# A change to a kernel

A Trainium2 kernel in raw Bass. Each change is traced through the code before it is run; then its result is given, and at the end why.

## The inputs

From the reference program:

~~~python
D_MODEL = 1024
BATCH = 1
SEQ = 128
DEPTH = 2
DEC_BATCH = 1
DEC_SEQ = 256
PAST_LEN = 128
GRID_W = 64
N_HEADS = 4
DK = D_MODEL // 8
DV = D_MODEL // 4
DK_TOT = N_HEADS * DK
DV_TOT = N_HEADS * DV
GATE_RANK = 16
GATE_TAU = 16.0
CHUNK = 64
N_GLA = (DEPTH + 1) // 2
N_MLSTM = DEPTH // 2
GLA_IN = 2 * DK_TOT + 2 * DV_TOT + 2 * GATE_RANK
MLSTM_IN = 2 * DK_TOT + 2 * DV_TOT + 4 * N_HEADS
N_GROUPS = 4
EXPERTS_PER_GROUP = 8
N_EXPERTS = N_GROUPS * EXPERTS_PER_GROUP
D_EXPERT = D_MODEL // 4
TOP_K_IN_GROUP = 2
DN_ALPHA = (2.0 * DEPTH) ** 0.25
DN_BETA = (8.0 * DEPTH) ** -0.25
LN_EPS = 1e-5
kernel_name = "hybrid_gla_mlstm_hmoe_diffusion_step"
F32 = jnp.float32
~~~

The reference program's inputs, by name, type and shape:

~~~text
x_prompt: float32 [1, 128, 1024]
x_sample: float32 [1, 256, 1024]
state_gla_S: float32 [1, 1, 2, 4, 128, 256]
state_mlstm_C: float32 [1, 1, 2, 4, 128, 256]
state_mlstm_n: float32 [1, 1, 2, 4, 128]
state_mlstm_m: float32 [1, 1, 2, 4]
c: float32 [1, 1024]
c_ctx: float32 [1024]
gla_w_in: float32 [1, 1024, 3104]
gla_w_gate: float32 [1, 2, 16, 512]
gla_b_gate: float32 [1, 2, 512]
gla_norm_g: float32 [1, 1024]
gla_w_out: float32 [1, 1024, 1024]
mlstm_w_in: float32 [1, 1024, 3088]
mlstm_b_gates: float32 [1, 4, 4]
mlstm_norm_g: float32 [1, 1024]
mlstm_w_out: float32 [1, 1024, 1024]
adaln_w: float32 [2, 1024, 6144]
adaln_b: float32 [2, 6144]
ln_g: float32 [2, 2, 1024]
ln_b: float32 [2, 2, 1024]
moe_w_group: float32 [2, 1024, 4]
moe_b_group: float32 [2, 4]
moe_w_expert: float32 [2, 1024, 32]
moe_b_expert: float32 [2, 32]
moe_w_gate: float32 [2, 32, 1024, 256]
moe_w_up: float32 [2, 32, 1024, 256]
moe_w_down: float32 [2, 32, 256, 1024]
~~~

## The kernel

This version passes the check below. Parts that the changes do not touch are left out, as marked.

~~~python
from contextlib import ExitStack
import numpy as np
import concourse.bass as bass
from concourse import mybir
F32 = mybir.dt.float32
BF16 = mybir.dt.bfloat16
I32 = mybir.dt.int32
ALU = mybir.AluOpType
ACT = mybir.ActivationFunctionType
AX = mybir.AxisListType.X
P = 128
D = 1024
KD = D // P
DEPTH = 2
N_CTX, N_LAT = 128, 256
N = N_CTX + N_LAT
NT = N // P
GRID_W = 64
H = 4
DK, DV = 128, 256
MV = DV // P
RANK = 16
TAU = 16.0
CH = 64
NCH = N // CH
NGRP, EPG = 4, 8
NE = NGRP * EPG
DE = 256
FE = DE // P
EPS = 1e-5
ALPHA = (2.0 * DEPTH) ** 0.25
CAP = 64
NS = 2 * N
NSP = NS + CAP
MAXJ = N // CAP - 1
MAXL = (NS - 1) // CAP // 2 * 2 + 2
SC = NS // P
G = 2
PIECE = 2048
CT = 4
MODN = PIECE // CT
MROUNDS = 6 * D // PIECE
BIG = 3.0e38
STREAMS = ((0, 0, N_CTX), (1, N_CTX, N))
G_MOD, G_HEAD, G_OUT, G_EXP = MROUNDS * KD // 3, H, 2, NE
ORDER = []
# ... lines 47 to 53 left out
GROUP = {what: n for n, what in enumerate(ORDER)}
EXP_AT = [GROUP["exp", l, 0] for l in range(DEPTH)]
N_GROUPS = [EXP_AT[l] + NE for l in range(DEPTH)]
MOD_BANK = {(0, 0): 2, (0, 1): 3, (0, 2): 4, (1, 0): 2, (1, 1): 3, (1, 2): 6}
AFTER = ((0, 3), (1, 0), (1, 3))
OUT_W = (256, 128, 128)
OUT_CHUNKS = [(j, c) for j in range(3) for c in range(OUT_W[j] // P)]
OUT_BANK = {2: 6, 3: 7, 4: 2}
N_STATES = 10
CHAIN = {(1, 0): (2, 3, 4, 5), (1, 1): (5, 4, 3, 2), (0, 0): (0, 1), (0, 1): (1, 0)}
def chain_steps(dirs):
    out = []
    for s in range(4):
        for lat, d in CHAIN:
            if d in dirs and s < len(CHAIN[lat, d]):
                out.append((lat, d, s, CHAIN[lat, d][s], (not lat) or s < 3))
    return out
def state_places(l):
    past, out = {}, []
    for dirs in (((0, 1),) if l == 0 else ((0,), (1,))):
        for lat, d, s, n, more in chain_steps(dirs):
            if more:
                out.append((6 + n % 2, past.get(n % 2)))
                past[n % 2] = len(out) - 1
    return out
def is_neg(v):
    return isinstance(v, int) and v < 0
def backbone_step(nc, A, O):
    ctx = ExitStack()
    with ctx:
        def sb(name, shape, dt=F32):
            return ctx.enter_context(nc.sbuf_tensor(name, shape, dt))
        def sem(name):
            return ctx.enter_context(nc.semaphore(name))
        bank = [ctx.enter_context(nc.psum_tensor(f"bank{i}", [P, 512], F32)) for i in range(8)]
        ring = sb("ring", [P, G, 3, PIECE])
# ... lines 90 to 110 left out
        ident = sb("ident", [P, P])
# ... lines 112 to 126 left out
        REGION = 22656
        region = sb("region", [P, REGION])
        taken = {"mix": 0, "moe": 0}
        def part(stage, *dims):
            size = int(np.prod(dims))
            a = taken[stage]
            taken[stage] += size
            assert taken[stage] <= REGION, (stage, taken)
            v = region[:, a:a + size]
            if len(dims) == 2:
                v = v.rearrange("p (a b) -> p a b", a=dims[0])
            if len(dims) == 3:
                v = v.rearrange("p (a b c) -> p a b c", a=dims[0], b=dims[1])
            if len(dims) == 4:
                v = v.rearrange("p (a b c d) -> p a b c d", a=dims[0], b=dims[1], c=dims[2])
            return v
# ... lines 143 to 180 left out
        mfin = sb("mfin", [H, 2])
        xg = part("moe", KD, NSP)
        yg = part("moe", KD, NSP)
        htok = part("moe", NT, D)
        cw = part("moe", SC, N)
        ysl = region[:, 0:SC * D].rearrange("p (a b) -> p a b", a=SC)
        sel = region[:, KD * NSP:KD * NSP + NT * NS].rearrange("p (a b) -> p a b", a=NT)
        pw = zT[:, 0:6, :].rearrange("p a b -> p (a b)").rearrange("p (a b) -> p a b", a=NT)
        htw = hT[:, 0:2, :].rearrange("p a b -> p (a b)")
        sg = part("moe", DE)
        hid = part("moe", DE)
        hidT = part("moe", FE, G * CAP)
        xs = part("moe", KD, G * CAP)
        lgt = part("moe", NT, NGRP + NE)
        R = {n: sb("r_" + n, [P, NT]) for n in ("gmax", "gpm", "gsum", "gw", "m1", "m2", "pm", "dd", "den", "w1", "w2", "s1", "s2")}
        gsc = sb("gsc", [P, NT, NGRP])
        goh = sb("goh", [P, NT, NGRP])
        e4 = part("moe", NT, NGRP, EPG)
        es = part("moe", NT, EPG)
        esc = part("moe", NT, EPG)
        eoh = part("moe", 2, NT, EPG)
        o12 = part("moe", 2, NT, NE)
        mb = sb("mb", [P, NT, NE], BF16)
        cnt = sb("cnt", [P, NE])
        cums = sb("cums", [P, NE])
        offs = sb("offs", [P, NE])
        slt = part("moe", NT, NE)
        offi = sb("offi", [1, NE], I32)
        xrow = [hT[0:1, 2 + i, 0:MAXJ * NE].rearrange("p (a b) -> p a b", a=MAXJ) for i in range(4)]
        xone = hT[0:1, 6, 0:MAXJ * NE]
        xlist = sb("xlist", [1, 2 * MAXL + 1])
        xlisti = sb("xlisti", [1, 2 * MAXL + 1], I32)
        evens = sb("evens", [1, MAXL // 2])
        S = {n: sem(n) for n in (
            "small_in", "c_in", "x_in", "state_in", "consts", "sc_zero", "silu_c", "mod_sb", "mod_cols", "z_norm", "y_ready", "mod_ready", "h_ready",
            "pj_ready", "pj_free", "gates_in", "logit_sb", "gate_sp", "gate_d", "e_ready",
            "scaled", "kt_ready", "kt_sb", "sc_ready", "am_ready", "num_ready", "num_sb", "ds_ready",
            "state_ready", "mean_ready", "cent", "sq_ready", "var_ready", "std_ready", "o_ready", "den_free", "num_cp",
            "fin_state", "yscaled", "z_ready", "lmean", "lcent", "lsq", "lvar", "lstd",
            "rt_ready", "rt_done", "gexp_in", "gexp", "assign", "ranks", "slots", "lists", "pw_ready", "xg_ready",
            "cw_ready", "xs_ready", "gu_ready", "sg_ready", "hid_ready", "ht_ready", "ht_sb", "dn_ready", "ya_done", "yd_done", "ysl_ready",
            "rows_ready", "rows_sb", "exp_in", "exp_out", "colps", "colsb", "y_out", "m_out", "fin_m",
            "dve_step", "act_step", "pool_step", "heads_done", "wgt_in", "wgate_in", "ring_back")}
        out_state = [sem(f"out_state{b}") for b in range(2)]
        used = [sem(f"used{j}") for j in range(3)]
        landed = [[sem(f"landed{u}_{j}") for j in range(3)] for u in range(G)]
        X = [{n: sem(f"x{n}{l}") for n in ("land", "xs", "gu", "sg", "hid", "ht", "hts", "dn", "ya", "yd")} for l in range(DEPTH)]
        SMALL = [(modb[:, :, :], A["modb"]), (lng[:, :, :], A["lng"]), (lnb[:, :, :], A["lnb"]),
                 (hng[:, :, :], A["hng"]), (posr[:, :, :], A["posr"]), (posc[:, :, :], A["posc"]),
                 (wglr[:, :, :], A["wglr"]), (bgate[:, :], A["bgate"]), (wrt[:, :, :, :], A["wrt"]), (brt[:, :, :], A["brt"]),
                 (n0[:, :], A["n0"]), (m0[:, :], A["m0"]), (bgt[:, :], A["bgt"])]
        N_SMALL = 16 * len(SMALL)
        N_CONST = 18
        PJ_HEAD = 2 + NT + MV
        N_PJ_L0 = 1 + 2 * H + H * PJ_HEAD + KD + 2 * NT + 2 * KD + SC + 2 * SC + KD
        PJ_END = [[1 + 2 * H + PJ_HEAD * (h + 1) for h in range(H)],
# ... lines 237 to 239 left out
        def _(sp):
            sp.dma_start(cT[:, :, :], A["cT"]).then_inc(S["c_in"], 16)
            def load(g, src, widths=(PIECE,) * 3):
                for j in range(3):
                    if g >= G:
                        sp.wait_ge(used[j], g - G + 1)
                    sp.dma_start(ring[:, g % G, j, 0:widths[j]], src(j)).then_inc(landed[g % G][j], 16)
            for g, (what, l, n) in enumerate(ORDER):
                if what == "mod":
                    load(g, lambda j: A["w_mod"][(l * G_MOD + n) * 3 + j])
                    if l == 0 and n == 2:
                        sp.dma_start(xT[:, :, :], A["xT"]).then_inc(S["x_in"], 16)
                    if l == 0 and n == G_MOD - 1:
                        sp.dma_start(st0[:, :, :], A["st_gla"]).then_inc(S["state_in"], 16)
                    continue
                if what == "in":
# ... lines 256 to 265 left out
                if l == 0:
                    sp.wait_ge(S["heads_done"], 1)
                    sp.dma_start(st0[:, :, :], A["st_ml"]).then_inc(S["state_in"], 16)
                assert g0 % G == 0
                p0 = l * NE // G
                def bring(i, u, j):
                    sp.dma_start(ring[:, u, j, :], A["w_moe"][bass.ds((l * NE + G * i + u) * 3 + j, 1)].rearrange("a p n -> p (a n)"))\
                      .then_inc(landed[u][j], 16)
                def up_weights(i):
                    for u in range(G):
                        sp.wait_ge(used[0], G * i + (g0 + u - G + 1))
                        bring(i, u, 0)
                    if isinstance(i, int) and i == 0:
                        sp.wait_ge(used[1], g0)
                    else:
                        sp.wait_ge(S["gu_ready"], i + p0)
                    for u in range(G):
                        bring(i, u, 1)
                def down_weights(i):
                    for u in range(G):
                        if isinstance(i, int) and i == 0:
                            sp.wait_ge(used[2], g0 + u - G + 1)
                        else:
                            sp.wait_ge(S["dn_ready"], G * i + (l * NE + u - G + 1))
                        bring(i, u, 2)
                up_weights(0)
                down_weights(0)
                up_weights(1)
                with sp.Fori(2, NE // G) as i:
                    up_weights(i)
                    down_weights(i - 1)
                down_weights(NE // G - 1)
                sp.wait_ge(S["lists"], l + 1)
                n_ext = sp.value_load(xlisti[0:1, 2 * MAXL:2 * MAXL + 1], min_val=0, max_val=MAXL // 2)
                with sp.If(n_ext > 0):
                    sp.wait_ge(S["gu_ready"], p0 + NE // G)
                    sp.wait_ge(S["dn_ready"], (l + 1) * NE)
                    with sp.Fori(0, n_ext) as i:
                        for u in range(G):
                            e = sp.value_load(xlisti[0:1, bass.ds(i * G + u, 1)], min_val=0, max_val=NE - 1)
                            for j in range(3):
                                sp.dma_start(ring[:, u, j, :],
                                             A["w_moe"][bass.ds((e + l * NE) * 3 + j, 1)].rearrange("a p n -> p (a n)"))\
                                  .then_inc(X[l]["land"], 16)
                        sp.wait_ge(X[l]["dn"], i * G + G)
                        sp.sem_inc(S["ring_back"], 1)
            for k in range(0, KD, 2):
                sp.wait_ge(S["y_ready"], k + 2)
                sp.dma_start(O["y"][:, k:k + 2], xT[:, k:k + 2, :]).then_inc(S["y_out"], 16)
            sp.wait_ge(S["y_out"], 16 * KD // 2)
        @block.gpsimd
        def _(pool):
            steps = [0]
            def own(ins):
                steps[0] += 1
                ins.then_inc(S["pool_step"], 1)
                pool.wait_ge(S["pool_step"], steps[0])
# ... lines 323 to 386 left out
        def _(pe):
            n_pj = [0]
            def pj():
                n = n_pj[0]
                n_pj[0] += 1
                if n >= 2:
                    pe.wait_ge(S["pj_free"], n - 1)
                return bank[n % 2]
            read_pieces = []
            def mm(out, lhsT, rhs, start, stop):
                ins = pe.matmul(out, lhsT, rhs, start=start, stop=stop, skip_group_check=True)
                if read_pieces and start and not stop:
                    ins.then_inc(used[read_pieces.pop()], 1)
                return ins
            n_ds = [0]
            def piece(gg, j):
                pe.wait_ge(landed[gg % G][j], 16 * (gg // G + 1))
                return ring[:, gg % G, j, :]
            def mod_piece(l, i):
                r, k = divmod(i, KD)
                w = piece(GROUP["mod", l, i // 3], i % 3).rearrange("p (c n) -> p c n", c=CT)
                b = bank[MOD_BANK[l, r]]
                for c in range(CT):
                    ins = pe.matmul(b[c * P // CT:(c + 1) * P // CT, :], scT[:, k, :], w[:, c, :],
                                    start=k == 0, stop=k == KD - 1, skip_group_check=True)
                    if c == 0 and read_pieces:
                        ins.then_inc(used[read_pieces.pop()], 1)
                ins.then_inc(used[i % 3], 1)
            def mod_turn(l, r):
                pe.wait_ge(S["mod_sb"], l * MROUNDS + r + 1)
                b = bank[MOD_BANK[l, r]]
                for c in range(MODN // P):
                    ins = pe.transpose(b[:, c * P:(c + 1) * P], modrow[:, c * P:(c + 1) * P], ident[:, :])
                ins.then_inc(S["mod_cols"], 1)
# ... lines 421 to 442 left out
            def project(l, h, n):
                project_half(l, h, 2 * n)
                project_half(l, h, 2 * n + 1)
            def head_mean(l, h):
                n = l * H + h
                pe.wait_ge(S["num_sb"], n + 1)
                for m in range(MV):
                    ins = mm(bank[4][:, 0:N], ones_v[:, :], num[:, m, :], m == 0, m == MV - 1)
                ins.then_inc(S["mean_ready"], 1)
            def head_var(l, h):
                n = l * H + h
                pe.wait_ge(S["sq_ready"], n + 1)
                if n >= 1:
                    pe.wait_ge(S["std_ready"], n)
                for m in range(MV):
                    ins = mm(bank[4][:, 0:N], ones_v[:, :], nsq[:, m, :], m == 0, m == MV - 1)
                ins.then_inc(S["var_ready"], 1)
            def attend_gla(h):
# ... lines 461 to 498 left out
                for x, (lat, d, s, n, more) in enumerate(steps):
# ... lines 500 to 512 left out
                    if more:
# ... lines 514 to 517 left out
                        mm(bank[bk][:, 0:DV], ktok[q, d, n // 2, :], vt[q, b, n // 2, :],
                           True, True).then_inc(S["ds_ready"], 1)
                        n_ds[0] += 1
                        made[lat, d, s] = n_ds[0]
                    if x == len(steps) - 1:
                        ins.then_inc(S["num_ready"], 1)
            def attend_mlstm(h):
# ... lines 525 to 538 left out
                for d in range(2):
                    for r in (wrow, einr, mir):
                        o = pj()
                        mm(o[:, 0:N], rowsel[:, h, :], r[0:H, d, :], True, True).then_inc(S["pj_ready"], 1)
                if h >= 1:
                    head_mean(1, h - 1)
# ... lines 545 to 549 left out
                for d in range(2):
# ... lines 551 to 570 left out
                    for x, (lat, d, s, n, more) in enumerate(steps):
# ... lines 572 to 582 left out
                        if more:
# ... lines 584 to 589 left out
                            mm(bank[bk][:, 0:DV], kw, vt[q, b, n // 2, :],
                               True, True).then_inc(S["ds_ready"], 1)
                            n_ds[0] += 1
                            made[lat, d, s] = n_ds[0]
# ... lines 594 to 596 left out
            def out_products(l, c, heads):
                q, (j, at) = c // len(OUT_CHUNKS), OUT_CHUNKS[c % len(OUT_CHUNKS)]
                w = piece(GROUP["out", l, q], j)[:, 0:OUT_W[j] * KD].rearrange("p (k n) -> p k n", k=KD)
                if 0 in heads:
                    if c in OUT_BANK:
                        n_pj[0] += 1
                        out_banks[c] = bank[OUT_BANK[c]]
                    else:
                        out_banks[c] = pj()
                for k in range(MV * heads[0], MV * heads[-1] + MV):
                    ins = mm(out_banks[c][:, 0:N], w[:, k, at * P:(at + 1) * P], oT[:, k, :], k == 0, k == KD - 1)
                return ins
            def finish_heads(l):
                begun = 0
                pe.wait_ge(S["o_ready"], (l + 1) * H - 1)
                pe.wait_ge(S["state_ready"], N_STATES * H * (l + 1))
                for step in ((head_mean, 1, head_var, 2) if l == 0 else (2, head_mean, 1, head_var, 2)):
                    if isinstance(step, int):
                        for _ in range(step):
                            out_products(l, begun, list(range(H - 1)))
                            begun += 1
                    else:
                        step(l, H - 1)
                return begun
            def out_projection(l, begun):
                pe.wait_ge(S["o_ready"], (l + 1) * H)
                for c in range(KD):
                    j, at = OUT_CHUNKS[c % len(OUT_CHUNKS)]
                    out_products(l, c, [H - 1] if c < begun else list(range(H))).then_inc(S["pj_ready"], 1)
                    if c >= 1:
                        norm_mean(2 * l, c - 1)
                    if at == OUT_W[j] // P - 1:
                        read_pieces.append(j)
            def norm_mean(x, k):
                pe.wait_ge(S["z_ready"], x * KD + k + 1)
                return mm(bank[4][:, 0:N], ones_d[:, :], zT[:, k, :], k == 0, k == KD - 1)
            def layer_norm(x):
                norm_mean(x, KD - 1).then_inc(S["lmean"], 1)
                for k in range(KD):
                    pe.wait_ge(S["lsq"], x * KD + k + 1)
                    ins = mm(bank[5][:, 0:N], ones_d[:, :], hT[:, k, :], k == 0, k == KD - 1)
                ins.then_inc(S["lvar"], 1)
# ... lines 639 to 660 left out
            def gather(l):
# ... lines 662 to 669 left out
                for c in range(SC):
                    b = pj()
                    for t in range(NT):
                        ins = pe.transpose(b[:, t * P:(t + 1) * P], pw[:, t, c * P:(c + 1) * P], ident[:, :])
                    ins.then_inc(S["pj_ready"], 1)
            def up_half(j, sig=None):
                for k in range(j * KD // 2, (j + 1) * KD // 2):
                    for u in range(G):
                        at = (k - j * KD // 2) * 2 * DE
                        ins = pe.matmul(bank[2][u * CAP:(u + 1) * CAP, :], xs[:, k, u * CAP:(u + 1) * CAP],
                                        ring[:, u, j, at:at + 2 * DE], start=k == 0, stop=k == KD - 1, skip_group_check=True)
                        if sig is not None and k == (j + 1) * KD // 2 - 1:
                            ins.then_inc(sig, 1)
                return ins
            def turn_hidden(sig):
                for f in range(FE):
                    ins = pe.transpose(bank[3][:, f * P:(f + 1) * P], hid[:, f * P:(f + 1) * P], ident[:, :])
                ins.then_inc(sig, 1)
            def down(u, sig):
                w = ring[:, u, 2, :].rearrange("p (f n) -> p f n", f=FE)
                for k in range(KD):
                    for f in range(FE):
                        ins = pe.matmul(bank[4 + u][:, k * CAP:(k + 1) * CAP], w[:, f, k * P:(k + 1) * P],
                                        hidT[:, f, u * CAP:(u + 1) * CAP], start=f == 0, stop=f == FE - 1, skip_group_check=True)
                ins.then_inc(sig, 1)
            def experts(l):
                g0 = EXP_AT[l]
                p0 = l * NE // G
                assert not read_pieces
                at = lambda i: i * 16 + 16 * (g0 // G + 1)
                def up_first(i):
                    pe.wait_ge(S["xs_ready"], i + (p0 + 1))
                    if not (isinstance(i, int) and p0 + i == 0):
                        pe.wait_ge(S["hid_ready"], i + p0)
                    for u in range(G):
                        pe.wait_ge(landed[u][0], at(i))
                    up_half(0, used[0])
                def up_second(i):
                    for u in range(G):
                        pe.wait_ge(landed[u][1], at(i))
                    up_half(1).then_inc(S["gu_ready"], 1)
                def turn_step(i):
                    pe.wait_ge(S["hid_ready"], i + (p0 + 1))
                    pe.sem_inc(used[1], G)
                    turn_hidden(S["ht_ready"])
                def down_step(i):
                    pe.wait_ge(S["ht_sb"], i + (p0 + 1))
                    if not (isinstance(i, int) and p0 + i == 0):
                        pe.wait_ge(S["ya_done"], i + p0)
                        pe.wait_ge(S["yd_done"], i + p0)
                    if not (isinstance(i, int) and i == 0):
                        pe.sem_inc(used[2], G)
                    for u in range(G):
                        pe.wait_ge(landed[u][2], at(i))
                        down(u, S["dn_ready"])
                up_first(0)
                up_second(0)
                up_first(1)
                turn_step(0)
                up_second(1)
                down_step(0)
                with pe.Fori(2, NE // G) as i:
                    up_first(i)
                    turn_step(i - 1)
                    up_second(i)
                    down_step(i - 1)
                turn_step(NE // G - 1)
                down_step(NE // G - 1)
                pe.wait_ge(S["ya_done"], p0 + NE // G)
                pe.wait_ge(S["yd_done"], p0 + NE // G)
                pe.sem_inc(used[2], G)
                pe.wait_ge(S["lists"], l + 1)
                n_ext = pe.value_load(xlisti[0:1, 2 * MAXL:2 * MAXL + 1], min_val=0, max_val=MAXL // 2)
                with pe.If(n_ext > 0):
                    with pe.Fori(0, n_ext) as i:
                        pe.wait_ge(X[l]["xs"], i + 1)
                        pe.wait_ge(X[l]["land"], i * 96 + 96)
                        up_half(0)
                        up_half(1).then_inc(X[l]["gu"], 1)
                        pe.wait_ge(X[l]["hid"], i + 1)
                        turn_hidden(X[l]["ht"])
                        pe.wait_ge(X[l]["hts"], i + 1)
                        for u in range(G):
                            down(u, X[l]["dn"])
                        pe.wait_ge(X[l]["ya"], i + 1)
                        pe.wait_ge(X[l]["yd"], i + 1)
            def combine(l):
                pe.wait_ge(S["cw_ready"], l + 1)
                for c in range(SC):
                    for q in range(2):
                        b = pj()
                        for k in range(4):
                            ins = pe.transpose(b[:, k * P:(k + 1) * P], yg[:, 4 * q + k, c * P:(c + 1) * P], ident[:, :])
                        ins.then_inc(S["pj_ready"], 1)
                        if l == 0 and q == 1:
                            mod_piece(1, c)
                if l == 0:
                    for i in range(SC, KD):
                        mod_piece(1, i)
                pe.wait_ge(S["ysl_ready"], l + 1)
                for k in range(KD):
                    b = pj()
# ... lines 772 to 850 left out
        def _(act):
# ... lines 852 to 859 left out
            def own(ins):
                steps[0] += 1
                ins.then_inc(S["act_step"], 1)
                act.wait_ge(S["act_step"], steps[0])
            def pj():
                n_pj[0] += 1
                act.wait_ge(S["pj_ready"], n_pj[0])
                return bank[(n_pj[0] - 1) % 2]
            def free(ins):
                ins.then_inc(S["pj_free"], 1)
# ... lines 870 to 885 left out
            def head_square(l, h):
                act.wait_ge(S["cent"], l * H + h + 1)
                f(nsq[:, :, :], num[:, :, :], ACT.Square).then_inc(S["sq_ready"], 1)
            def head_std(l, h):
                act.wait_ge(S["var_ready"], l * H + h + 1)
                if l * H + h >= 1:
                    act.wait_ge(S["o_ready"], l * H + h)
                f(rs, bank[4][:, 0:N], ACT.Sqrt, bias=epst[:, 0:1]).then_inc(S["std_ready"], 1)
            def attend_gla(h):
                for d in range(2):
                    act.wait_ge(S["kt_ready"], 2 * h + d + 1)
                    if h >= 1:
                        act.wait_ge(S["ds_ready"], N_STATES * h)
                    f(ktok[:, d, :, :], bank[7][:, 0:N], ACT.Copy).then_inc(S["kt_sb"], 1)
                if h >= 1:
                    head_square(0, h - 1)
# ... lines 902 to 912 left out
            def take_sums(h, d):
                act.wait_ge(S["num_ready"], H + 2 * h + d + 1)
                if h >= 1:
                    act.wait_ge(S["o_ready"], H + h)
                for m in range(MV):
                    ins = f((num, nsq)[d][:, m, :], bank[2 + m][:, 0:N], ACT.Copy)
                ins.then_inc(S["num_cp"], 1)
# ... lines 920 to 968 left out
            def scaled_by_gate(l, x, p):
                act.wait_ge(S["mod_ready"], MROUNDS * l + 2 + x % 2)
                for k in range(KD):
                    b = pj()
                    if x % 2 == 0 and k in OUT_BANK:
                        b = bank[OUT_BANK[k]]
                    for s, a, z in STREAMS:
                        ins = f(zT[:, k, a:z], b[:, a:z], ACT.Copy, scale=mod[:, l, p * KD + k, s:s + 1])
                    ins.then_inc(S["pj_free"], 1)
                    act.wait_ge(S["pj_free"], n_pj[0])
                    act.sem_inc(S["yscaled"], 1)
            for l in range(DEPTH):
# ... lines 981 to 1003 left out
                else:
# ... lines 1005 to 1021 left out
                    f(cols[:, :, :], bank[7][:, 0:12 * H], ACT.Copy)
                    f(dec[:, :, :], bank[7][:, 64:64 + 2 * H * NCH], ACT.Copy).then_inc(S["colsb"], 1)
                    act.wait_ge(S["colsb"], 1)
                for h in range(H):
# ... lines 1026 to 1030 left out
                for t in range(NT):
                    for q in range(2):
                        free(f(htok[:, t, q * 512:(q + 1) * 512], pj()[:, :], ACT.Copy))
                act.wait_ge(S["gexp_in"], 2 * l + 1)
                f(gsc[:, :, :], gsc[:, :, :], ACT.Exp).then_inc(S["gexp"], 1)
# ... lines 1036 to 1038 left out
                for q in range(2):
                    for k in range(KD):
                        free(f(xg[:, k, q * N:(q + 1) * N], pj()[:, 0:N], ACT.Copy))
                act.wait_ge(S["pj_free"], n_pj[0])
                act.sem_inc(S["xg_ready"], 1)
                for c in range(SC):
                    free(f(cw[:, c, :], pj()[:, 0:N], ACT.Copy))
                act.wait_ge(S["pj_free"], n_pj[0])
                act.sem_inc(S["cw_ready"], 1)
                e0 = l * NE
                p0 = l * NE // G
                def gate(i):
                    act.wait_ge(S["gu_ready"], i + (p0 + 1))
                    f(sg, bank[2][:, 0:DE], ACT.Silu).then_inc(S["sg_ready"], 1)
                def keep_hidden(i):
                    act.wait_ge(S["ht_ready"], i + (p0 + 1))
                    f(hidT.rearrange("p a b -> p (a b)"), bank[3][:, 0:FE * P], ACT.Copy).then_inc(S["ht_sb"], 1)
                def place(off):
                    return f(yg[:, :, bass.ds(off, CAP)], bank[4][:, :].rearrange("p (k n) -> p k n", k=KD), ACT.Copy)
                def keep_y(i):
                    off = act.value_load(offi[0:1, bass.ds(i * G, 1)], min_val=0, max_val=NS)
                    act.wait_ge(S["dn_ready"], i * G + (e0 + 1))
                    if not (isinstance(i, int) and p0 + i == 0):
                        act.wait_ge(S["yd_done"], i + p0)
                    place(off).then_inc(S["ya_done"], 1)
                gate(0)
                with act.Fori(1, NE // G) as i:
                    keep_hidden(i - 1)
                    gate(i)
                    keep_y(i - 1)
                keep_hidden(NE // G - 1)
                keep_y(NE // G - 1)
                act.wait_ge(S["lists"], l + 1)
                n_ext = act.value_load(xlisti[0:1, 2 * MAXL:2 * MAXL + 1], min_val=0, max_val=MAXL // 2)
                with act.If(n_ext > 0):
                    act.wait_ge(S["yd_done"], p0 + NE // G)
                    with act.Fori(0, n_ext) as i:
                        off = act.value_load(xlisti[0:1, bass.ds(i * G + MAXL, 1)], min_val=0, max_val=NS)
                        act.wait_ge(X[l]["gu"], i + 1)
                        f(sg, bank[2][:, 0:DE], ACT.Silu).then_inc(X[l]["sg"], 1)
                        act.wait_ge(X[l]["ht"], i + 1)
                        f(hidT.rearrange("p a b -> p (a b)"), bank[3][:, 0:FE * P], ACT.Copy).then_inc(X[l]["hts"], 1)
                        act.wait_ge(X[l]["dn"], i * G + 1)
                        place(off).then_inc(X[l]["ya"], 1)
                        act.wait_ge(X[l]["yd"], i + 1)
                for c in range(SC):
                    for q in range(2):
                        free(f(ysl[:, c, q * 512:(q + 1) * 512], pj()[:, :], ACT.Copy))
                act.wait_ge(S["pj_free"], n_pj[0])
                act.sem_inc(S["ysl_ready"], 1)
                scaled_by_gate(l, 2 * l + 1, 5)
                normalise(2 * l + 1)
        @block.vector
        def _(dve):
            steps = [0]
            def own(ins):
                steps[0] += 1
                ins.then_inc(S["dve_step"], 1)
                dve.wait_ge(S["dve_step"], steps[0])
            def behind(ins):
                steps[0] += 1
                return ins.then_inc(S["dve_step"], 1)
            def catch_up():
                dve.wait_ge(S["dve_step"], steps[0])
            def mod_rows(l, r):
                i = r * KD + KD - 1
                dve.wait_ge(used[i % 3], GROUP["mod", l, i // 3] + 1)
                dve.tensor_copy(modrow[:, :], bank[MOD_BANK[l, r]][:, :]).then_inc(S["mod_sb"], 1)
            def mod_columns(l, r):
                n = l * MROUNDS + r + 1
                dve.wait_ge(S["mod_cols"], n)
                c = slice(r * 2 * KD, (r + 1) * 2 * KD)
                got = bank[MOD_BANK[l, r]][:, :].rearrange("p (b c x) -> p c b x", b=MODN // P, c=CT)[:, :, :, 0:2]
                own(dve.tensor_tensor(mod[:, l, c, :].rearrange("p (c b) s -> p c b s", c=CT), got,
                                      modb[:, l, c].rearrange("p (c b) -> p c b", c=CT).unsqueeze(3).broadcast_to([P, CT, MODN // P, 2]), ALU.add))
                if r != 1:
                    a = (1 if r == 0 else 4) * KD
                    own(dve.tensor_scalar(mod[:, l, a:a + KD, :], mod[:, l, a:a + KD, :], 1.0, None, ALU.add))
                dve.sem_inc(S["mod_ready"], 1)
            def modulate(l, p):
                for k in range(KD):
                    for s, a, z in STREAMS:
                        ins = dve.tensor_scalar(hT[:, k, a:z], xT[:, k, a:z], mod[:, l, (p + 1) * KD + k, s:s + 1],
                                                mod[:, l, p * KD + k, s:s + 1], ALU.mult, ALU.add)
                    ins.then_inc(S["h_ready"], 1)
# ... lines 1124 to 1188 left out
            def head_norm(l, h):
                b = h % 2
                if l == 0:
                    dve.wait_ge(S["num_sb"], h + 1)
                dve.wait_ge(S["mean_ready"], l * H + h + 1)
                for m in range(MV):
                    ins = dve.tensor_tensor(num[:, m, :], num[:, m, :], bank[4][:, 0:N], ALU.subtract)
                ins.then_inc(S["cent"], 1)
            def head_scale(l, h):
                b = h % 2
                dve.wait_ge(S["cent"], l * H + h + 1)
                dve.wait_ge(S["std_ready"], l * H + h + 1)
                own(dve.reciprocal(rs, rs))
                for m in range(MV):
                    behind(dve.scalar_tensor_tensor(out=num[:, m, :], in0=num[:, m, :], scalar=hng[:, l, 2 * h + m:2 * h + m + 1],
                                                    in1=rs, op0=ALU.mult, op1=ALU.mult))
                catch_up()
                for m in range(MV):
                    ins = dve.tensor_tensor(oT[:, 2 * h + m, :], num[:, m, :], rT[:, b, m, :], ALU.mult)
                ins.then_inc(S["o_ready"], 1)
# ... lines 1209 to 1220 left out
            for l in range(DEPTH):
# ... lines 1222 to 1276 left out
                def scale_gla(h, parts):
                    b = h % 2
                    dve.wait_ge(S["pj_free"], PJ_END[0][h] - PJ_HEAD + 2)
                    for part in parts:
                        for d in range(2):
                            for e, src in (((eb, kT), (ec, kT)), ((ea, qT), (ed, qT)))[part]:
                                ins = dve.tensor_tensor(e[:, d * H + h, :], e[:, d * H + h, :], src[:, b, :], ALU.mult)
                    if 1 in parts:
                        ins.then_inc(S["scaled"], 1)
# ... lines 1286 to 1308 left out
                        def between(s):
                            if s == 0 and h >= 1:
                                head_scale(0, h - 1)
                            if s == 1 and h + 1 < H:
                                scale_gla(h + 1, (0,))
# ... lines 1314 to 1336 left out
                            def between(s):
                                if s == 0 and d == 0 and h >= 1:
                                    head_scale(1, h - 1)
# ... lines 1340 to 1361 left out
                def first(onehot, scores, top, pm, w):
                    behind(dve.tensor_reduce(top, scores, AX, ALU.max))
                    catch_up()
                    own(dve.tensor_tensor(onehot, scores, top.unsqueeze(2).broadcast_to([P, NT, w]), ALU.is_equal))
                    own(dve.tensor_tensor(onehot, onehot, ramp[:, EPG - w:EPG].unsqueeze(1).broadcast_to([P, NT, w]), ALU.mult))
                    own(dve.tensor_reduce(pm, onehot, AX, ALU.max))
                    own(dve.tensor_tensor(onehot, onehot, pm.unsqueeze(2).broadcast_to([P, NT, w]), ALU.is_equal))
# ... lines 1369 to 1440 left out
                own(dve.tensor_tensor(start, start, ob(xone[:, 0:NE]), ALU.min))
                own(dve.tensor_scalar(start, start, float(-NS), None, ALU.add))
                for i in range(MAXL):
                    own(dve.scalar_tensor_tensor(out=pos, in0=key, scalar=float(i + 1), in1=eidx[:, :, :], op0=ALU.is_equal, op1=ALU.mult))
                    own(dve.tensor_reduce(xlist[:, i:i + 1], flat(pos), AX, ALU.add))
                    own(dve.scalar_tensor_tensor(out=pos, in0=key, scalar=float(i + 1), in1=start, op0=ALU.is_equal, op1=ALU.mult))
                    own(dve.tensor_reduce(xlist[:, MAXL + i:MAXL + i + 1], flat(pos), AX, ALU.add))
                own(dve.tensor_scalar(xlist[:, MAXL:2 * MAXL], xlist[:, MAXL:2 * MAXL], float(NS), None, ALU.add))
                own(dve.tensor_copy(xlisti[:, :], xlist[:, :]))
                dve.sem_inc(S["lists"], 1)
                e0 = l * NE
                p0 = l * NE // G
                def take(off, u):
                    return dve.tensor_copy(xs[:, :, u * CAP:(u + 1) * CAP], xg[:, :, bass.ds(off, CAP)])
                def bring_x(i):
                    off = [dve.value_load(offi[0:1, bass.ds(i * G + u, 1)], min_val=0, max_val=NS) for u in range(G)]
                    if not (isinstance(i, int) and p0 + i == 0):
                        dve.wait_ge(S["gu_ready"], i + p0)
                    for u in range(G):
                        ins = take(off[u], u)
                    ins.then_inc(S["xs_ready"], 1)
                def hidden():
                    return dve.tensor_tensor(hid, sg, bank[2][:, DE:2 * DE], ALU.mult)
                def keep_hidden(i):
                    dve.wait_ge(S["sg_ready"], i + (p0 + 1))
                    hidden().then_inc(S["hid_ready"], 1)
                def place(off):
                    return dve.tensor_copy(yg[:, :, bass.ds(off, CAP)], bank[5][:, :].rearrange("p (k n) -> p k n", k=KD))
                def keep_y(i):
                    off = dve.value_load(offi[0:1, bass.ds(i * G + 1, 1)], min_val=0, max_val=NS)
                    dve.wait_ge(S["dn_ready"], i * G + (e0 + 2))
                    dve.wait_ge(S["ya_done"], i + (p0 + 1))
                    place(off).then_inc(S["yd_done"], 1)
                dve.wait_ge(S["xg_ready"], l + 1)
                bring_x(0)
                bring_x(1)
                keep_hidden(0)
                with dve.Fori(2, NE // G) as i:
                    bring_x(i)
                    keep_hidden(i - 1)
                    keep_y(i - 2)
                keep_hidden(NE // G - 1)
                keep_y(NE // G - 2)
                keep_y(NE // G - 1)
                n_ext = dve.value_load(xlisti[0:1, 2 * MAXL:2 * MAXL + 1], min_val=0, max_val=MAXL // 2)
                with dve.If(n_ext > 0):
                    with dve.Fori(0, n_ext) as i:
                        off = [dve.value_load(xlisti[0:1, bass.ds(i * G + (MAXL + u), 1)], min_val=0, max_val=NS) for u in range(G)]
                        for u in range(G):
                            ins = take(off[u], u)
                        ins.then_inc(X[l]["xs"], 1)
                        dve.wait_ge(X[l]["sg"], i + 1)
                        hidden().then_inc(X[l]["hid"], 1)
                        dve.wait_ge(X[l]["dn"], i * G + G)
                        dve.wait_ge(X[l]["ya"], i + 1)
                        place(off[1]).then_inc(X[l]["yd"], 1)
                if l == 0:
                    mod_rows(1, 0)
                    mod_columns(1, 0)
                    def mod_next(k):
                        if k == 4:
                            mod_rows(1, 1)
                        if k == KD - 1:
                            mod_columns(1, 1)
# ... lines 1505 to 1509 left out
def kernel(x_prompt, x_sample, state_gla_S, state_mlstm_C, state_mlstm_n, state_mlstm_m, c, c_ctx,
# ... lines 1511 to 1516 left out
    def feat(a):
        a = np.asarray(a)
        a = a.reshape(a.shape[:-1] + (a.shape[-1] // P, P))
        return np.moveaxis(a, -1, 0)
    def rows(a, cols):
        a = np.asarray(a)[:, cols]
        return a.reshape(-1, P, a.shape[1]).transpose(1, 0, 2).reshape(P, -1)
    def tokens(a):
        return np.asarray(a).reshape(-1, KD, P).transpose(2, 1, 0)
# ... lines 1526 to 1547 left out
    def emb(n):
        a = np.arange(n, dtype=np.float32)[:, None] * freqs
        return np.concatenate([np.sin(a), np.cos(a)], -1).reshape(n, KD // 2, P).transpose(2, 1, 0)
    ins = {
        "xT": np.concatenate([tokens(x_prompt[0]), tokens(x_sample[0])], 2),
        "cT": tokens(np.stack([np.asarray(c_ctx), np.asarray(c[0])])),
        "modb": feat(adaln_b),
        "lng": feat(np.asarray(ln_g).reshape(2 * DEPTH, D)),
        "lnb": feat(np.asarray(ln_b).reshape(2 * DEPTH, D)),
# ... lines 1557 to 1574 left out
    ins = {n: np.ascontiguousarray(a) for n, a in ins.items()}
    A = {n: nc.dram_tensor("in_" + n, a.shape, mybir.dt.from_np(a.dtype), kind="ExternalInput").ap() for n, a in ins.items()}
    O = {n: nc.dram_tensor("out_" + n, s, F32, kind="ExternalOutput").ap() for n, s in outs.items()}
# ... lines 1578 to 1583 left out
~~~

## The check

Each version is built for the chip and then run in the instruction-level simulator with its race detector on. The run must end, and the outputs must be finite and agree with the reference within bounds. A version can fail by a data race, a semaphore race, a deadlock, NaN or inf, wrong values, a read of memory that it has not written, or a refusal by the build. The simulator fills memory that was never written with NaN and refuses most reads of bytes that still belong to an earlier tile.

## Change 1, to the kernel above

~~~diff
--- before.py
+++ after.py
@@ -191,6 +191,7 @@
         hid = part("moe", DE)
         hidT = part("moe", FE, G * CAP)
         xs = part("moe", KD, G * CAP)
+        ytok = part("moe", D)
         lgt = part("moe", NT, NGRP + NE)
         R = {n: sb("r_" + n, [P, NT]) for n in ("gmax", "gpm", "gsum", "gw", "m1", "m2", "pm", "dd", "den", "w1", "w2", "s1", "s2")}
         gsc = sb("gsc", [P, NT, NGRP])
@@ -218,7 +219,7 @@
             "state_ready", "mean_ready", "cent", "sq_ready", "var_ready", "std_ready", "o_ready", "den_free", "num_cp",
             "fin_state", "yscaled", "z_ready", "lmean", "lcent", "lsq", "lvar", "lstd",
             "rt_ready", "rt_done", "gexp_in", "gexp", "assign", "ranks", "slots", "lists", "pw_ready", "xg_ready",
-            "cw_ready", "xs_ready", "gu_ready", "sg_ready", "hid_ready", "ht_ready", "ht_sb", "dn_ready", "ya_done", "yd_done", "ysl_ready",
+            "cw_ready", "xs_ready", "gu_ready", "sg_ready", "hid_ready", "ht_ready", "ht_sb", "dn_ready", "yt_a", "yt_d", "yr_ready", "ya_done", "yd_done", "ysl_ready",
             "rows_ready", "rows_sb", "exp_in", "exp_out", "colps", "colsb", "y_out", "m_out", "fin_m",
             "dve_step", "act_step", "pool_step", "heads_done", "wgt_in", "wgate_in", "ring_back")}
         out_state = [sem(f"out_state{b}") for b in range(2)]
@@ -286,7 +287,7 @@
                         if isinstance(i, int) and i == 0:
                             sp.wait_ge(used[2], g0 + u - G + 1)
                         else:
-                            sp.wait_ge(S["dn_ready"], G * i + (l * NE + u - G + 1))
+                            sp.wait_ge(S["dn_ready"], G * i + l * NE)
                         bring(i, u, 2)
                 up_weights(0)
                 down_weights(0)
@@ -692,6 +693,18 @@
                         ins = pe.matmul(bank[4 + u][:, k * CAP:(k + 1) * CAP], w[:, f, k * P:(k + 1) * P],
                                         hidT[:, f, u * CAP:(u + 1) * CAP], start=f == 0, stop=f == FE - 1, skip_group_check=True)
                 ins.then_inc(sig, 1)
+            def down_tokens(sig):
+                for y in range(2):
+                    for f in range(FE):
+                        for u in range(G):
+                            w = ring[:, u, 2, f * D + y * D // 2:f * D + (y + 1) * D // 2]
+                            ins = pe.matmul(bank[4 + y][u * CAP:(u + 1) * CAP, :], hidT[:, f, u * CAP:(u + 1) * CAP], w,
+                                            start=f == 0, stop=f == FE - 1, skip_group_check=True)
+                    ins.then_inc(sig, 1)
+            def turn_y(sig):
+                for k in range(KD):
+                    ins = pe.transpose(bank[6 + k // 4][:, k % 4 * P:(k % 4 + 1) * P], ytok[:, k * P:(k + 1) * P], ident[:, :])
+                ins.then_inc(sig, 1)
             def experts(l):
                 g0 = EXP_AT[l]
                 p0 = l * NE // G
@@ -715,13 +728,19 @@
                 def down_step(i):
                     pe.wait_ge(S["ht_sb"], i + (p0 + 1))
                     if not (isinstance(i, int) and p0 + i == 0):
+                        pe.wait_ge(S["yt_a"], i + p0)
+                        pe.wait_ge(S["yt_d"], i + p0)
+                    for u in range(G):
+                        pe.wait_ge(landed[u][2], at(i))
+                    down_tokens(S["dn_ready"])
+                def turn_down(i):
+                    if not (isinstance(i, int) and p0 + i == 0):
                         pe.wait_ge(S["ya_done"], i + p0)
                         pe.wait_ge(S["yd_done"], i + p0)
-                    if not (isinstance(i, int) and i == 0):
-                        pe.sem_inc(used[2], G)
-                    for u in range(G):
-                        pe.wait_ge(landed[u][2], at(i))
-                        down(u, S["dn_ready"])
+                    pe.wait_ge(S["yt_a"], i + (p0 + 1))
+                    pe.wait_ge(S["yt_d"], i + (p0 + 1))
+                    pe.sem_inc(used[2], G)
+                    turn_y(S["yr_ready"])
                 up_first(0)
                 up_second(0)
                 up_first(1)
@@ -731,13 +750,15 @@
                 with pe.Fori(2, NE // G) as i:
                     up_first(i)
                     turn_step(i - 1)
+                    turn_down(i - 2)
                     up_second(i)
                     down_step(i - 1)
                 turn_step(NE // G - 1)
+                turn_down(NE // G - 2)
                 down_step(NE // G - 1)
+                turn_down(NE // G - 1)
                 pe.wait_ge(S["ya_done"], p0 + NE // G)
                 pe.wait_ge(S["yd_done"], p0 + NE // G)
-                pe.sem_inc(used[2], G)
                 pe.wait_ge(S["lists"], l + 1)
                 n_ext = pe.value_load(xlisti[0:1, 2 * MAXL:2 * MAXL + 1], min_val=0, max_val=MAXL // 2)
                 with pe.If(n_ext > 0):
@@ -1055,18 +1076,30 @@
                     f(hidT.rearrange("p a b -> p (a b)"), bank[3][:, 0:FE * P], ACT.Copy).then_inc(S["ht_sb"], 1)
                 def place(off):
                     return f(yg[:, :, bass.ds(off, CAP)], bank[4][:, :].rearrange("p (k n) -> p k n", k=KD), ACT.Copy)
-                def keep_y(i):
-                    off = act.value_load(offi[0:1, bass.ds(i * G, 1)], min_val=0, max_val=NS)
+                def keep_tokens(i):
                     act.wait_ge(S["dn_ready"], i * G + (e0 + 1))
                     if not (isinstance(i, int) and p0 + i == 0):
-                        act.wait_ge(S["yd_done"], i + p0)
-                    place(off).then_inc(S["ya_done"], 1)
+                        act.wait_ge(S["yr_ready"], i + p0)
+                    f(ytok[:, 0:D // 2], bank[4][:, :], ACT.Copy).then_inc(S["yt_a"], 1)
+                def keep_y(i):
+                    off = [act.value_load(offi[0:1, bass.ds(i * G + u, 1)], min_val=0, max_val=NS) for u in range(G)]
+                    act.wait_ge(S["yr_ready"], i + (p0 + 1))
+                    for u in range(G):
+                        ins = f(yg[:, 0:KD // 2, bass.ds(off[u], CAP)],
+                                bank[6][:, :].rearrange("p (k n) -> p k n", k=KD // 2)[:, :, u * CAP:(u + 1) * CAP], ACT.Copy)
+                    ins.then_inc(S["ya_done"], 1)
                 gate(0)
-                with act.Fori(1, NE // G) as i:
+                keep_hidden(0)
+                gate(1)
+                keep_tokens(0)
+                with act.Fori(2, NE // G) as i:
                     keep_hidden(i - 1)
+                    keep_y(i - 2)
                     gate(i)
-                    keep_y(i - 1)
+                    keep_tokens(i - 1)
                 keep_hidden(NE // G - 1)
+                keep_y(NE // G - 2)
+                keep_tokens(NE // G - 1)
                 keep_y(NE // G - 1)
                 act.wait_ge(S["lists"], l + 1)
                 n_ext = act.value_load(xlisti[0:1, 2 * MAXL:2 * MAXL + 1], min_val=0, max_val=MAXL // 2)
@@ -1466,11 +1499,18 @@
                     hidden().then_inc(S["hid_ready"], 1)
                 def place(off):
                     return dve.tensor_copy(yg[:, :, bass.ds(off, CAP)], bank[5][:, :].rearrange("p (k n) -> p k n", k=KD))
+                def keep_tokens(i):
+                    dve.wait_ge(S["dn_ready"], i * G + (e0 + 2))
+                    if not (isinstance(i, int) and p0 + i == 0):
+                        dve.wait_ge(S["yr_ready"], i + p0)
+                    dve.tensor_copy(ytok[:, D // 2:D], bank[5][:, :]).then_inc(S["yt_d"], 1)
                 def keep_y(i):
-                    off = dve.value_load(offi[0:1, bass.ds(i * G + 1, 1)], min_val=0, max_val=NS)
-                    dve.wait_ge(S["dn_ready"], i * G + (e0 + 2))
-                    dve.wait_ge(S["ya_done"], i + (p0 + 1))
-                    place(off).then_inc(S["yd_done"], 1)
+                    off = [dve.value_load(offi[0:1, bass.ds(i * G + u, 1)], min_val=0, max_val=NS) for u in range(G)]
+                    dve.wait_ge(S["yr_ready"], i + (p0 + 1))
+                    for u in range(G):
+                        ins = dve.tensor_copy(yg[:, KD // 2:KD, bass.ds(off[u], CAP)],
+                                              bank[7][:, :].rearrange("p (k n) -> p k n", k=KD // 2)[:, :, u * CAP:(u + 1) * CAP])
+                    ins.then_inc(S["yd_done"], 1)
                 dve.wait_ge(S["xg_ready"], l + 1)
                 bring_x(0)
                 bring_x(1)
@@ -1478,10 +1518,12 @@
                 with dve.Fori(2, NE // G) as i:
                     bring_x(i)
                     keep_hidden(i - 1)
+                    keep_tokens(i - 2)
                     keep_y(i - 2)
                 keep_hidden(NE // G - 1)
-                keep_y(NE // G - 2)
-                keep_y(NE // G - 1)
+                for i in (NE // G - 2, NE // G - 1):
+                    keep_tokens(i)
+                    keep_y(i)
                 n_ext = dve.value_load(xlisti[0:1, 2 * MAXL:2 * MAXL + 1], min_val=0, max_val=MAXL // 2)
                 with dve.If(n_ext > 0):
                     with dve.Fori(0, n_ext) as i:
~~~

### Trace

1. Hunks in order.
   - `ytok = part("moe", D)` goes in after `xs`, moving `lgt` and later moe parts up by 1024 floats.
   - Three semaphores are added: `yt_a`, `yt_d`, `yr_ready`.
   - SP: the third-piece wait becomes `G * i + l * NE` for both u.
   - PE: `down_tokens` (banks 4, 5) and `turn_y` (banks 6, 7) are added. `down_step` is split, with a new `turn_down`; the `used[2]` increments move.
   - ACT: `keep_tokens` is new, `keep_y` reads bank 6 for both u, and the loop is peeled.
   - DVE: likewise with banks 5 and 7.
   - The extra-pair path keeps `down` and `place`.

2. Space. The printed moe parts, in floats:
   - xg 6656, yg 6656, htok 3072, cw 2304, sg 256, hid 256, hidT 256, xs 1024: 20480.
   - ytok takes 20480 to 21504.
   - lgt 108, e4 96, es 24, esc 24, eoh 48, o12 192, slt 96: end at 22092.

   In bytes, 88368 against 90624, so the `assert` holds. `region` itself does not grow. Floats 21068 to 22092 are newly used by moe. Which mix buffer lay there is left out, and the fixed views `ysl` and `sel` end at 6144 and 8960, well below. The printed lines show no late access to those bytes.

3. Shapes of the products. `hidT[:, f, u*CAP:(u+1)*CAP]` gives K=128, M=64. The moving operand is `ring[:, u, 2, f*D + y*512 : f*D + (y+1)*512]`, at most column 2048 = PIECE, and follows the old `(f n)` view with n=1024. The output is 512 fp32 columns, one bank, at partition 0 or 64. With f outside and u inside, two accumulation groups are open in one bank. Does the second `start` clear the first? The Trainium skill says that a start clears bits over the bank in the quadrants written only; u=0 writes quadrants 0 and 1, u=1 writes 2 and 3, so the groups are independent.

4. Layout. Row u*64+t of `ytok` is token t of expert u. `turn_y` puts feature chunk k in bank 6 + k//4, columns k%4*128 onward, with tokens along the free axis. ACT takes `[P, 4, 64]` at `u * CAP` of each 128 into `yg[:, 0:4, off:off+64]`; DVE takes chunks 4 to 7 from bank 7. Shapes agree, and so does the feature order that the old `place` gave. All 128x1024 of `ytok` is written by two 512-column copies before `turn_y`, which waits `yt_a` and `yt_d` at `i + (p0 + 1)`.

5. Reuse of each buffer, layer 0.
   - Bank 4/5: `down_step(1)` waits `yt_a >= 1`, `yt_d >= 1`, raised by the copies of pair 0. In layer 1, pair 0 waits 16 of each.
   - `ytok`: `keep_tokens(1)` waits `yr_ready >= 1`, raised on the last transpose of pair 0. TensorE matmuls complete in order, so all eight have read.
   - Bank 6/7: `turn_down(1)` waits `ya_done >= 1`, `yd_done >= 1`, raised by the last copy of each engine.
   - `hidT`: `keep_hidden(1)` waits `ht_ready >= 2`, which PE issues after `down_step(0)`.
   - Bank 3: `turn_step(1)` follows `down_step(0)`, which waited `ht_sb >= 1`.

   Do earlier readers of banks 6 and 7 clash? The out-projection chunks in them are read by ACT and followed by waits on `pj_free`; any DVE reader precedes `yt_d` in that queue. MOD_BANK (1, 2) is bank 6, but layer 1's pieces start in `combine(0)`, after both done-waits of 16.

6. Bank collisions. ACT may read bank 4 at `dn_ready` 2i+1 while PE fills bank 5; DVE waits 2i+2. ACT reads only 6 and DVE only 7 in `keep_y`. No two engines share a bank at once.

7. Ring slot 2. For pair 1 SP waits `dn_ready >= 2`, and for pair 15 `>= 30`: every matmul of the previous pair finished. Under the new y-outer loop the old u=0 target 2i-1 would have come while slot 0 was still in use, so the changed constant is needed and sufficient. `used[2]` gets 2 in each of 16 `turn_down` calls: 32, as before (15*2 plus the removed final 2). The last comes after pair 15's downs ended, and layer waits on g0 see the same totals.

8. Is there a cycle?
   - PE first trips: up_first 0, up_second 0, up_first 1, turn_step 0, up_second 1, down_step 0; at i=2: up_first 2, turn_step 1, turn_down 0, up_second 2, down_step 1.
   - ACT: gate 0, hidden 0, gate 1, tokens 0; at i=2: hidden 1, y 0, gate 2, tokens 1.
   - DVE: x 0, x 1, hidden 0; at i=2: x 2, hidden 1, tokens 0, y 0.

   `turn_down(0)` needs `yt_a` 1 (ACT after gate 1, which needs `gu_ready` 2, already past) and `yt_d` 1 (DVE after hidden 1, which needs gate 1). ACT y 0 then gets `yr_ready` 1. Gate 2 needs up_second 2, which follows turn_down 0.

   Trip i=9: turn_down 7 needs tokens 7, done by ACT at trip 8 and by DVE at trip 9 after x 9 and hidden 8. SP at trip 9 needs `gu_ready` 9 (up_second 8) and `dn_ready` 16 (down_step 7), both earlier than up_first 9.

   Last: turn_step 15, turn_down 14, down_step 15, turn_down 15 against ACT hidden 15, y 14, tokens 15, y 15 and DVE hidden 15, tokens 14, y 14, tokens 15, y 15. Each wait has an earlier source. At i=2 in layer 0, `turn_down(i - 2)` and DVE `keep_tokens(i - 2)` wait for value 0, met at once.

9. Overlapping windows in `yg`. Offsets are packed, so the 64-column windows of experts u=0 and u=1 can overlap, and the later must win. Formerly ACT then DVE, ordered by `ya_done` and `yd_done`. Those waits are gone: ACT owns chunks 0 to 3 and DVE chunks 4 to 7, so no cross-engine overlap remains. Within one engine the two copies run u=0 then u=1 with no semaphore between. Is that a write-write race? Both queues are strict FIFO by the Trainium skill; the same-engine hazard it measures is a read of a fresh write, and neither copy reads `yg`. The code elsewhere signals a loop's completion on its last instruction alone. The next pair is ordered through `turn_down`. Order appears kept, though this is the least firmly closed point.

10. Extra pairs. PE waits `ya_done` and `yd_done` at 16(l+1) before the old `down`, so banks 4 and 5 are empty. ACT waits `yd_done` before its full-width `place`; DVE's `place` waits X `ya`. `combine` reads `yg` after the same waits. `offi` is read by ACT first after gate 1, hence after DVE wrote it.

11. Engine legality: ACT and DVE read fp32 PSUM and write SBUF; transposes are 128x128 fp32. Three more semaphores bring the list to about 113.

12. Weighing: no failure was found. The riskiest access is the overlapping pair of `yg` copies on one engine, closed by FIFO order and by the semaphore chain between pairs; next is the newly used tail of `region`. The forecast is that the check is passed.

Verdict before the run: it passes the check (chance of passing: 77 in 100).

### Result

The version failed with a data race.

~~~text
RaceCondition: Single-core race (core 0)
WRITE(region) without proper synchronization with prior op WRITE(region) which is DVE instruction #329, but this WRITE is only synchronized with DVE instructions through #328.
Prior Instruction I-5996 : DVE TensorCopy out=[dt.float32@region_set:R[DVE_tmp_6001][[22656, 128], [832, 4], [1, 64]]] in=[dt.float32@bank7_set:[[512, 128], [128, 4], [1, 64]]] 
Current Instruction I-6003 : DVE TensorCopy out=[dt.float32@region_set:R[DVE_tmp_6008][[22656, 128], [832, 4], [1, 64]]] in=[dt.float32@bank7_set+64:[[512, 128], [128, 4], [1, 64]]]  update:S[yd_done]++1
~~~

## Trying a fix

The message names two DVE copies from bank7 into `region`: prior I-5996, DVE #329, reads at offset 0 (u=0), and current I-6003 reads at +64 (u=1) and raises `yd_done`. The current one is synchronized with DVE only through #328. They are the copies of the new `keep_y`. Windows are 64 wide and offsets packed, so they can overlap, and nothing waits for u=0. Step 9 raised this pair but closed it by FIFO order, which the check does not accept as completion. The old split over ACT and DVE had `ya_done` between them. ACT's bank 6 copies have the same slip. Each engine needs a completion wait between its copies. `own` counts in Python, so it cannot follow `Fori`; a counter per engine, indexed by pair, leaves all `ya_done` and `yd_done` totals unchanged.

~~~diff
--- before.py
+++ after.py
@@ -220,5 +220,5 @@
             "fin_state", "yscaled", "z_ready", "lmean", "lcent", "lsq", "lvar", "lstd",
             "rt_ready", "rt_done", "gexp_in", "gexp", "assign", "ranks", "slots", "lists", "pw_ready", "xg_ready",
-            "cw_ready", "xs_ready", "gu_ready", "sg_ready", "hid_ready", "ht_ready", "ht_sb", "dn_ready", "yt_a", "yt_d", "yr_ready", "ya_done", "yd_done", "ysl_ready",
+            "cw_ready", "xs_ready", "gu_ready", "sg_ready", "hid_ready", "ht_ready", "ht_sb", "dn_ready", "yt_a", "yt_d", "yr_ready", "yp_a", "yp_d", "ya_done", "yd_done", "ysl_ready",
             "rows_ready", "rows_sb", "exp_in", "exp_out", "colps", "colsb", "y_out", "m_out", "fin_m",
             "dve_step", "act_step", "pool_step", "heads_done", "wgt_in", "wgate_in", "ring_back")}
@@ -1086,4 +1086,7 @@
                     act.wait_ge(S["yr_ready"], i + (p0 + 1))
                     for u in range(G):
+                        if u:
+                            ins.then_inc(S["yp_a"], 1)
+                            act.wait_ge(S["yp_a"], i + (p0 + 1))
                         ins = f(yg[:, 0:KD // 2, bass.ds(off[u], CAP)],
                                 bank[6][:, :].rearrange("p (k n) -> p k n", k=KD // 2)[:, :, u * CAP:(u + 1) * CAP], ACT.Copy)
@@ -1509,4 +1512,7 @@
                     dve.wait_ge(S["yr_ready"], i + (p0 + 1))
                     for u in range(G):
+                        if u:
+                            ins.then_inc(S["yp_d"], 1)
+                            dve.wait_ge(S["yp_d"], i + (p0 + 1))
                         ins = dve.tensor_copy(yg[:, KD // 2:KD, bass.ds(off[u], CAP)],
                                               bank[7][:, :].rearrange("p (k n) -> p k n", k=KD // 2)[:, :, u * CAP:(u + 1) * CAP])
~~~

On each engine u=0 now completes before u=1 writes. The new counters rise once a pair, reach 16 in layer 0, and layer 1 first waits for 17, so no wait outruns its source. The next pair stays ordered through `turn_down` and `yr_ready`, and the extra pairs through PE's two waits. Two more semaphores fit as well. What remains is a fault hidden behind this one, such as layer 1's mix buffers over the tail of `region`, whose lines are left out; that seems unlikely. Chance of passing: 86 in 100.

The patched version passed the check.

The run confirms that the patched version passes, not that it behaves so on a chip, where it was not run. The patch cures the fault: in each `keep_y` the u=1 copy starts after u=0 has completed. It gives up only the freedom to issue those two copies without a wait between them, and the layout and engine split stay. The message named the DVE pair alone, so the ACT hunk was added by reading, and no run shows that it was needed.

## Why change 1 failed

The rule comes from the message, which shows it for DVE: there a write must be ordered by a semaphore wait or an explicit drain behind an earlier overlapping write, even on one engine. `NS` is 768 slots over 32 experts, 24 on average, against windows of 64. The lines that compute `offi` are left out, so which windows overlap is inferred from these sizes. The conflict between the two writes is what the message reports.

Harm on a chip is unclear: the Trainium skill gives DVE and ACT strict FIFO queues and measures stale same-engine reads, a different case from two overlapping writes.

The trace in hindsight. Step 9 asked "Is that a write-write race?", then closed it with "Both queues are strict FIFO", taking issue order as completion order for writes. The remark that other code signals "on its last instruction alone" was no support: `modulate`, `take` and `head_norm` write disjoint slices, so nothing within their loops needs ordering. The printed code shows the opposite habit where DVE touches its own bytes again: `own(...)` waits on `dve_step` after `tensor_tensor(mod...)` before the in-place add, and `behind` is followed by `catch_up`.

Step 12 repeated the closing. Step 11's "about 113" semaphores recounts to 116 in the printed declarations, and to 118 in the patched version. The space sum in step 2 and the wait counts in steps 5, 7 and 8 hold.

To carry over. When a change moves overlapping dynamic-offset writes from two engines onto one, check that the removed cross-engine waits are replaced by a semaphore wait, direct or through another engine, or by an explicit drain, that puts the later write after the completion of the earlier one. For overlapping writes on DVE or ACT, queue order alone does not satisfy this race detector.
